# A change to a kernel

A Trainium2 kernel in raw Bass. Each change is traced through the code before it is run; then its result is given, and at the end why.

## The inputs

From the reference program:

~~~python
D_MODEL = 1024
BATCH = 1
SEQ = 1024
DEPTH = 1
DEC_BATCH = 8
DEC_SEQ = 4
PAST_LEN = 2048
PAGE_SIZE = 128
A_HEADS = 8
A_HD = 64
A_W = A_HEADS * A_HD
A_LORA_W = 64
A_LORA_A = 64
A_LORA_G = 128
LNX_EPS = 64e-5
L2_EPS = 1e-24
B_GROUPS = 4
B_GW = 128
B_W = B_GROUPS * B_GW
POOL_WINDOWS = (2, 4, 8, 16)
POOL_BUF = 15
C_HEADS = 8
C_HD = 64
C_W = C_HEADS * C_HD
C_KV = 2
C_HPG = C_HEADS // C_KV
C_KVW = C_KV * C_HD
CMP_BLOCK = 64
N_SEL = 16
WINDOW = 512
Q_BLOCK = 128
FORCE_SCORE = 1e4
NEG = -1e30
N_BUCKETS = 32
MAX_DIST = 128
N_MEM = 256
M_HEADS = 4
M_HD = 128
M_W = M_HEADS * M_HD
D_FF = 4 * D_MODEL
RMS_EPS = 1e-6
OFF_R = 0
OFF_WL = OFF_R + A_W
OFF_K = OFF_WL + A_LORA_W
OFF_V = OFF_K + A_W
OFF_AL = OFF_V + A_W
OFF_GL = OFF_AL + A_LORA_A
A_COLS = OFF_GL + A_LORA_G
OFF_POOL = A_COLS
OFF_Q = OFF_POOL + B_W
OFF_KV = OFF_Q + C_W
OFF_CG = OFF_KV + 6 * C_KVW
OFF_MG = OFF_CG + 3 * C_HEADS
N_IN = OFF_MG + 3 * D_MODEL
~~~

The reference program's inputs, by name, type and shape:

~~~text
x_prompt: float32 [1, 1024, 1024]
x_sample: float32 [8, 4, 1024]
state_rwkv: float32 [1, 8, 8, 64, 64]
state_shift: float32 [1, 8, 1792]
state_pool: float32 [1, 8, 15, 512]
cache_cmp_k: float32 [1, 160, 128, 2, 64]
cache_cmp_v: float32 [1, 160, 128, 2, 64]
cache_slc_k: float32 [1, 160, 128, 2, 64]
cache_slc_v: float32 [1, 160, 128, 2, 64]
cache_win_k: float32 [1, 8, 512, 2, 64]
cache_win_v: float32 [1, 8, 512, 2, 64]
cache_mem_k: float32 [1, 8, 256, 4, 128]
cache_mem_v: float32 [1, 8, 256, 4, 128]
page_table: int32 [8, 16]
mem_prompt: float32 [1, 256, 1024]
rel_bias: float32 [32, 8]
norm_mix_g: float32 [1, 1024]
w_in: float32 [1, 1024, 6680]
shift_mu: float32 [1, 1792]
rwkv_w0: float32 [1, 512]
rwkv_w2: float32 [1, 64, 512]
rwkv_a0: float32 [1, 512]
rwkv_a2: float32 [1, 64, 512]
rwkv_g2: float32 [1, 128, 512]
rwkv_kk: float32 [1, 512]
rwkv_ka: float32 [1, 512]
rwkv_rk: float32 [1, 8, 64]
rwkv_lnx_g: float32 [1, 512]
rwkv_lnx_b: float32 [1, 512]
pool_w: float32 [1, 4, 128, 128]
pool_scale: float32 [1, 512]
nsa_q_g: float32 [1, 64]
nsa_k_g: float32 [1, 3, 64]
w_br_a: float32 [1, 512, 1024]
w_br_b: float32 [1, 512, 1024]
w_br_c: float32 [1, 512, 1024]
w_out: float32 [1, 1024, 1024]
norm_memx_g: float32 [1, 1024]
norm_mem_g: float32 [1, 1024]
w_mq: float32 [1, 1024, 512]
w_mk: float32 [1, 1024, 512]
w_mv: float32 [1, 1024, 512]
mem_q_g: float32 [1, 128]
mem_k_g: float32 [1, 128]
w_mo: float32 [1, 512, 1024]
norm_ffn_g: float32 [1, 1024]
w_ff1: float32 [1, 1024, 4096]
w_ff2: float32 [1, 4096, 1024]
~~~

## The kernel

This version passes the check below. Parts that the changes do not touch are left out, as marked.

~~~python
from contextlib import ExitStack
import numpy as np
import concourse.bass as bass
from concourse import mybir
class Shared:
    pass
F32 = mybir.dt.float32
I32 = mybir.dt.int32
F32R = mybir.dt.float32r
ALU = mybir.AluOpType
ACT = mybir.ActivationFunctionType
AX = mybir.AxisListType
P = 128
D = 1024
KD = D // P
TP = 1024
DB, DT = 8, 4
TS = DB * DT
T = TP + TS
# ... lines 20 to 23 left out
NTI = TP // P
# ... lines 25 to 43 left out
B_R, B_K, B_V, B_WA, B_G, B_POOL, B_Q = 0, 4, 8, 12, 13, 14, 18
NSHIFT = 14
# ... lines 46 to 54 left out
def shape_constants():
    cols, sheets = {}, []
    def put(name, a):
        b = np.zeros((P, a.shape[1]), np.float32)
        b[:a.shape[0]] = a
        cols[name] = (sum(s.shape[1] for s in sheets), a.shape[1])
        sheets.append(b)
# ... lines 62 to 66 left out
    def chunk_masks(tag, n, levels, size):
        i, t = np.arange(n)[:, None], np.arange(n)[None, :]
        same = i // size == t // size
        put("strict" + tag, (same & (i < t)) * 1.0)
        put("incl" + tag, (same & (i <= t)) * 1.0)
        c = np.arange(32)[None, :]
        r = i % 32
        put("eye" + tag, (r == c) * 1.0)
        for l in range(levels):
# ... lines 76 to 83 stand in the diff
    put("edge", np.where(r[:, None] < r[None, :], 0.0, NEG))
    put("edgeT", np.where(r[None, :] < r[:, None], 0.0, NEG))
    put("own16", (r[:, None] // 16 == np.arange(8)[None, :]) * 1.0)
    put("rep16", (np.arange(16)[:, None] == r[None, :] % 16) * 1.0)
    m = np.zeros((P, 2))
    m[64, 0] = m[65, 1] = 1
    put("shiftrow", m)
    put("poolcnt", np.concatenate([np.repeat((1.0 / np.minimum(w, np.arange(16) + 1))[None], P, 0)
# ... lines 92 to 104 left out
    put("edgeS", np.where(np.arange(4)[None, :] <= t[:, None], NEG, 0.0))
    put("grp", (r[:, None] % 32 // 16 == np.arange(2)[None, :]) * 1.0)
    put("mhead", (r[:, None] % 32 // 4 == np.arange(4)[None, :]) * 1.0)
    put("heads4", ((r[:, None] // 16 == r[None, :] // 16) & (t[:, None] == t[None, :])) * 1.0)
    m = np.arange(-14, 16)
    put("cmask", (r[:, None] - 64 * m[None, :] - 63 >= 0) * 1.0)
    resident = sum(x.shape[1] for x in sheets)
# ... lines 112 to 118 stand in the diff
    ratio = np.log(np.maximum(n, 1) / 16) / np.log(8)
    bucket = np.where(n < 16, n, np.minimum(16 + (ratio * 16).astype(np.int64), 31))
    onehot = (bucket[None, :] == np.arange(32)[:, None]) & (dist >= 0)[None]
    onehot = np.concatenate([onehot, (dist < 0)[None]], 0)
    return cols, resident, np.concatenate(sheets, 1).astype(np.float32), keep.astype(np.float32), onehot.astype(np.float32)
CCOL, RESIDENT, SHEET, KEEP, ONEHOT = shape_constants()
def stage_load(nc, K):
    ctx = ExitStack()
    with ctx:
# ... lines 128 to 130 left out
        block = ctx.enter_context(nc.Block())
# ... lines 132 to 136 left out
        def _(e):
            e.dma_start(K.cst[:, :], K.d["sheet"][:, 0:RESIDENT]).then_inc(s_const, 16)
            e.dma_start(K.keep[:, :], K.d["keep"].partition_broadcast(P)).then_inc(s_const, 16)
# ... lines 140 to 176 left out
        def _(e):
            e.wait_ge(s_const, 48)
            ident = K.c("ident")
            e.wait_ge(s_prow, 16 * K.n_prow)
            e.transpose(K.ps[:, 4, 0:NPAR], prow[:, :], ident[0:NPAR, 0:NPAR]).then_inc(s_par, 1)
# ... lines 182 to 214 left out
def side_moves(block, K, name, moves):
    s_moved = K.sem(name + "_moved")
    @block.gpsimd
    def _(e):
        for dst, src in moves:
            e.dma_start(dst, src).then_inc(s_moved, 16)
        e.wait_ge(s_moved, 16 * len(moves))
def stage_rms(nc, K, name, src, hi, lo, gain, ntok, moves=()):
    nchunk = -(-ntok // NW)
    w = ntok // nchunk
    ctx = ExitStack()
# ... lines 226 to 228 left out
        block = ctx.enter_context(nc.Block())
# ... lines 230 to 276 left out
        def _(e):
            for m in range(nblk):
                e.activation(hi[:, m, :], src[:, m, :], ACT.Copy).then_inc(s_hi, 1)
        @block.vector
        def _(e):
            for m in range(nblk):
                e.wait_ge(s_hi, m + 1)
                e.tensor_tensor(lo[:, m, :], src[:, m, :], hi[:, m, :].bitcast(F32), ALU.subtract)
NRAW = 3
NSPL = 2
def weight_slots(nc, K, ctx, tag, kb, nraw=NRAW):
# ... lines 288 to 292 left out
    W.s_in = K.sems(tag + "_weights_in", nraw)
# ... lines 294 to 299 left out
    for src in pieces:
# ... lines 301 to 321 left out
def stage_proj_a(nc, K, xs, first, count, xh, xl, moves=()):
    ctx = ExitStack()
# ... lines 324 to 330 left out
        block = ctx.enter_context(nc.Block())
# ... lines 332 to 338 left out
        def _(e):
            for m in range(count):
                load_block(e, W, m, [K.d["w_in"][0, :, c0:c0 + w] for c0, w in BLOCKS[first + m]])
        @block.tensor
        def _(e):
            for m in range(count):
                e.wait_ge(W.s_lo, m + 1)
                if m >= 2:
                    e.wait_ge(s_raw, m - 1)
                product(e, K, W, m, xh, xl, 3 * (m % 2), range(KD)).then_inc(W.s_mm, 1)
# ... lines 349 to 398 left out
def stage_rwkv_prep(nc, K, xs, ld):
    KK, A, L = K.oA, K.oB, K.oC
    ctx = ExitStack()
    with ctx:
# ... lines 403 to 405 left out
        block = ctx.enter_context(nc.Block())
        s_w, s_th = K.sem("rw_lora_in"), K.sem("rw_tanh")
        s_z, s_sig = K.sem("rw_lora_product"), K.sem("rw_sigmoid")
# ... lines 409 to 411 left out
        def _(e):
            e.dma_start(w2[0:64, :], K.d["rwkv_w2"][0]).then_inc(s_w, 16)
            e.dma_start(w2[64:128, :], K.d["rwkv_a2"][0]).then_inc(s_w, 16)
        @block.scalar
        def _(e):
            e.activation(xs[0:64, B_WA, :], xs[0:64, B_WA, :], ACT.Tanh).then_inc(s_th, 1)
            for m in range(8):
                e.wait_ge(s_z, m + 1)
                dst = (ld if m < 4 else A)[:, m % 4, :].rearrange("p (c n) -> p c n", c=NC3)
# ... lines 421 to 475 left out
def stage_rwkv_scan(nc, K, xs, ld, tag, n, levels, nchunk, tbase, S0, mid):
    KK, B, L = K.oA, K.oB, K.oC
    sample = tag == "S"
    ctx = ExitStack()
    with ctx:
        C = 32
        FINE, COARSE = levels
        nb = n // C
        sb = lambda nm, sh: ctx.enter_context(nc.sbuf_tensor("sc" + tag + nm, sh, F32))
        D1, D2 = sb("D1", [P, 4, n]), sb("D2", [P, 4, n])
        EN = sb("EN", [P, 4, n])
        NB = min(2, nchunk)
        KtR2 = sb("KtR", [P, NB, 4, 2, n])
        Bt2, Kc2 = sb("Bt", [P, NB, 4, n]), sb("Kc", [P, NB, 4, n])
        fac = sb("fac", [P, NB, 4])
        BtT, KcT, VT = sb("BtT", [n, 512]), sb("KcT", [n, 512]), sb("VT", [n, 512])
        MT, RBT, NT, RKT = (sb(x, [n, 8, n]) for x in ("MT", "RBT", "NT", "RKT"))
        X, XT = (sb(x, [n, 8, C]) for x in ("X", "XT"))
        MD, Mn = sb("MD", [n, 8, C]), sb("Mn", [n, FINE, 8, C])
        T1 = sb("T1", [n, 8, 2 * C])
# ... lines 496 to 500 left out
        RH, SA = xs[0:n, B_WA, 0:512], xs[0:n, B_WA, 512:1024]
# ... lines 502 to 505 left out
        block = ctx.enter_context(nc.Block())
        sem = lambda nm: K.sem(f"sc{tag}_{nm}")
        s_d, s_e = sem("exponents"), sem("decays")
        s_prep = sem("operands")
        s_tr, s_trc = sem("turned"), sem("turned_copied")
        s_ab, s_msk = sem("scores"), sem("scores_masked")
        s_mn, s_t1, s_t1c, s_z, s_x = sem("level_masked"), sem("level_half"), sem("level_half_copied"), sem("level_step"), sem("inverse_updated")
        s_rh, s_rhc, s_sa, s_sac = sem("rhs"), sem("rhs_copied"), sem("corrections"), sem("corrections_copied")
        s_y, s_yc, s_st, s_stu = sem("outputs"), sem("outputs_copied"), sem("state_sum"), sem("state_updated")
        s_dg, s_md, s_zero = sem("blocks_unpacked"), sem("blocks_packed"), sem("inverse_zeroed")
        NST = FINE + COARSE
        ps = K.ps
        bank = lambda h: 2 * (h % 2) + h // 4
# ... lines 519 to 529 left out
        def _(e):
            def exponents(i):
                if sample:
                    e.tensor_copy(D1[:, :, :], L[:, :, tok(i)])
                else:
                    e.tensor_tensor(D1[:, :, :], L[:, :, tok(i)], mid_of(i), ALU.subtract)
                e.drain()
                e.tensor_tensor(D2[:, :, :], D1[:, :, :], ld[:, :, tok(i)], ALU.subtract).then_inc(s_d, 1)
# ... lines 538 to 556 left out
            for i in range(nchunk):
                KtR = KtR2[:, i % NB, :, :, :]
# ... lines 559 to 612 left out
                if sample:
                    e.drain()
                    bm = K.c("batch")[0:n, :].unsqueeze(2).to_broadcast([n, DB, 64])
                    for h in range(8):
# ... lines 617 to 621 left out
                        pp = 64 * (h % 2)
# ... lines 623 to 693 left out
        def _(e):
# ... lines 695 to 698 left out
            for i in range(nchunk):
# ... lines 700 to 702 left out
                for l in range(FINE):
                    e.tensor_tensor(Mn[:, l, :, :], MD[:, :, :], msk(f"lvl{l + 1}").to_broadcast([n, 8, C]),
                                    ALU.mult).then_inc(s_mn, 1)
        @block.tensor
        def _(e):
            ident = K.c("ident")
            for i in range(nchunk):
                e.wait_ge(s_prep, (2 if sample else 1) * (i + 1))
                KtR, Bt, Kc = KtR2[:, i % NB, :, :, :], Bt2[:, i % NB, :, :], Kc2[:, i % NB, :, :]
# ... lines 712 to 715 left out
                if i >= 1:
                    e.wait_ge(s_yc, i)
                for src, b0 in ((Bt, 0), (Kc, 4)):
                    if b0:
                        e.wait_ge(s_trc, 3 * i + 3)
                        if i >= 1:
                            e.wait_ge(s_stu, i)
                    for h in range(8):
                        pp = 64 * (h % 2)
                        e.matmul(ps[0:n, b0 + bank(h), 256 * pos(h):256 * pos(h) + 2 * n], src[pp:pp + 64, h // 2, :],
                                 KtR[pp:pp + 64, h // 2, :, :].rearrange("p z n -> p (z n)"), start=True, stop=True).then_inc(s_ab, 1)
                e.wait_ge(s_msk, 16 * i + 8)
                for h in range(8):
                    pp = 64 * (h % 2)
# ... lines 730 to 734 left out
                for l in range(NST):
                    if l < FINE:
                        e.wait_ge(s_mn, FINE * i + l + 1)
                    elif l == FINE + 1:
                        e.wait_ge(s_dg, i + 1)
                    for z in range(2):
# ... lines 741 to 753 left out
                        mm.then_inc(s_t1, 1)
                    for z in range(2):
# ... lines 756 to 773 left out
                        mm.then_inc(s_z, 1)
                e.wait_ge(s_x, 2 * (NST + 1) * (i + 1))
                e.wait_ge(s_msk, 16 * i + 16)
                for h in range(8):
                    pp, hh = 64 * (h % 2), h // 2
# ... lines 779 to 785 left out
                mm.then_inc(s_rh, 1)
                e.wait_ge(s_rhc, i + 1)
# ... lines 788 to 790 left out
                mm.then_inc(s_sa, 1)
                e.wait_ge(s_sac, i + 1)
                for h in range(8):
                    pp, hh = 64 * (h % 2), h // 2
# ... lines 795 to 802 left out
                mm.then_inc(s_y, 1)
                if sample:
                    for h in range(8):
                        pp = 64 * (h % 2)
                        e.wait_ge(s_sac, h + 2)
                        o = ps[pp:pp + 64, 4 + h % 2, :]
                        e.matmul(o, BtT[:, 64 * h:64 * h + 64], SAB[:, 0, :, :].rearrange("p b d -> p (b d)"), start=True, stop=False)
                        e.matmul(o, KcT[:, 64 * h:64 * h + 64], SAB[:, 1, :, :].rearrange("p b d -> p (b d)"), start=False, stop=True).then_inc(s_st, 1)
                else:
                    for h in range(8):
                        pp, hh = 64 * (h % 2), h // 2
                        o = ps[pp:pp + 64, 4, 64 * hh:64 * hh + 64]
# ... lines 815 to 820 stand in the diff
    nm = f"st{tag}{'i' if src is not None else 'o'}"
    with ctx:
        rows = ctx.enter_context(nc.sbuf_tensor(nm + "rows", [64, nb, 8, 64], F32))
        low = ctx.enter_context(nc.sbuf_tensor(nm + "low", [64, nb, 8, 64], F32)) if outs is not None else None
        block = ctx.enter_context(nc.Block())
        s_in, s_t, s_c = K.sem(nm + "_in"), K.sem(nm + "_turned"), K.sem(nm + "_copied")
        s_low, s_out = K.sem(nm + "_lowered"), K.out_sem(nm + "_stored")
        st4 = S0 if tag == "S" else S0[:, :, :].unsqueeze(2)
        if src is not None:
            @block.sync
            def _(e):
                e.dma_start(rows[:, :, :, :], src.rearrange("b h i j -> i b h j")).then_inc(s_in, 16)
            @block.tensor
            def _(e):
                e.wait_ge(s_in, 16)
# ... lines 836 to 842 left out
            def _(e):
                for b in range(nb):
                    e.wait_ge(s_t, b + 1)
                    for z in range(2):
                        e.tensor_copy(st4[64 * z:64 * z + 64, :, b, :],
                                      K.ps[0:64, b % 2, :].rearrange("p (c z d) -> p c z d", z=2, d=64)[:, :, z, :])
                    e.drain().then_inc(s_c, 1)
        else:
# ... lines 851 to 869 left out
            def _(e):
                e.wait_ge(s_c, nb)
                e.dma_start(outs.rearrange("b h i j -> i b h j"), rows[:, :, :, :]).then_inc(s_out, 16)
                e.wait_ge(s_out, 16)
def stage_rwkv_out(nc, K, xs):
    Y = K.oA
    ctx = ExitStack()
    with ctx:
# ... lines 878 to 882 left out
        block = ctx.enter_context(nc.Block())
# ... lines 884 to 887 left out
        bank = lambda z: K.ps[:, 3 * z:3 * z + 3, 0:NW]
        @block.sync
        def _(e):
            e.dma_start(g2[:, :], K.d["rwkv_g2"][0]).then_inc(s_w, 16)
            e.dma_start(spread[:, :], head_map(K, "H")).then_inc(s_w, 16)
        @block.scalar
        def _(e):
            e.activation(xs[:, B_G, :], xs[:, B_G, :], ACT.Sigmoid).then_inc(s_sg, 1)
# ... lines 896 to 972 left out
        def _(e):
            for dst, src in moves:
                e.dma_start(dst, src).then_inc(s_moved, 16)
            e.wait_ge(s_moved, 16 * len(moves))
def stage_tail_rows(nc, K, rows):
    ctx = ExitStack()
    with ctx:
        block = ctx.enter_context(nc.Block())
        s_t, s_c, s_out = K.sem("tail_turned"), K.sem("tail_copied"), K.out_sem("tail_stored")
        @block.tensor
        def _(e):
            for b in range(B_Q):
                mm = e.transpose(K.ps[0:TAIL, b // 4, P * (b % 4):P * (b % 4) + P], K.utail[:, b, :], K.c("ident"))
            mm.then_inc(s_t, 1)
        @block.vector
        def _(e):
            e.wait_ge(s_t, 1)
            e.tensor_copy(rows[:, :, :].rearrange("p b n -> p (b n)"),
                          K.ps[0:TAIL, 0:5, :].rearrange("p a n -> p (a n)")[:, 0:B_Q * P]).then_inc(s_c, 1)
        pieces = [(b, at, c0, w) for b in range(NSHIFT) for at, (c0, w) in zip((0, 64), BLOCKS[b])]
        K.tail_stores = 2 * len(pieces) + 2 + DB
        @block.sync
        def _(e):
            e.dma_start(K.d["s_state_pool"][0, :, 0:15 - DT, :], K.d["state_pool"][0, :, DT:15, :]).then_inc(s_out, 16)
            e.wait_ge(s_c, 1)
            for b, at, c0, w in pieces:
                e.dma_start(K.d["p_state_shift"][0, :, c0:c0 + w], rows[14:15, b, at:at + w]).then_inc(s_out, 16)
# ... lines 1000 to 1008 left out
def stage_pool(nc, K, up):
    ctx = ExitStack()
    with ctx:
        sb = lambda nm, sh: ctx.enter_context(nc.sbuf_tensor("po_" + nm, sh, F32))
        srow = sb("state", [DB * 15, 512])
# ... lines 1014 to 1017 left out
        block = ctx.enter_context(nc.Block())
        s_in, s_t, s_cp, s_c2 = K.sem("po_in"), K.sem("po_turned"), K.sem("po_extended"), K.sem("po_state_copied")
        s_d, s_z, s_w = K.sem("po_differences"), K.sem("po_mapped"), K.sem("po_scaled")
        @block.sync
        def _(e):
            e.dma_start(srow[:, :], K.d["state_pool"][0].rearrange("b t n -> (b t) n")).then_inc(s_in, 16)
            e.dma_start(pw[:, :, :], K.d["pool_w"][0].rearrange("g c n -> c g n")).then_inc(s_in, 16)
# ... lines 1025 to 1076 left out
    ctx = ExitStack()
# ... lines 1078 to 1081 left out
        block = ctx.enter_context(nc.Block())
        s_map = K.sem(name + "_map_in")
        @block.sync
        def _(e):
            e.dma_start(spread[:, :], head_map(K, heads)).then_inc(s_map, 16)
# ... lines 1087 to 1090 left out
        def _(e):
            for c in range(4):
                if c >= 2:
                    e.wait_ge(s_sum, c - 1)
                e.activation(sq[:, c % 2, :], q[:, c, :], ACT.Square).then_inc(s_sq, 1)
            e.wait_ge(s_me, 1)
            e.activation(rt[:, :], rt[:, :], ACT.Sqrt).then_inc(s_rt, 1)
# ... lines 1098 to 1127 left out
    ctx = ExitStack()
# ... lines 1129 to 1132 left out
        block = ctx.enter_context(nc.Block())
        s_in, s_hi, s_lo, s_mm, s_cp = K.sems("kv_w_in", 2), K.sem("kv_high"), K.sem("kv_low"), K.sem("kv_product"), K.sem("kv_copied")
# ... lines 1135 to 1137 left out
        def _(e):
            for q in range(8):
                z, k = q // 4, 2 * (q % 4)
                if q >= 2:
                    e.wait_ge(s_lo, q - 1)
                e.dma_start(raw[:, q % 2, :, :], K.d["w_in"][0, P * k:P * k + 2 * P, OFF_KV + HW * z:OFF_KV + HW * z + HW]
                            .rearrange("(k p) n -> p k n", p=P)).then_inc(s_in[q % 2], 16)
# ... lines 1145 to 1175 left out
        def _(e):
            for q in range(8):
                e.wait_ge(s_hi, q + 1)
                k = 2 * (q % 4)
                e.tensor_tensor(wl[:, k:k + 2, :], raw[:, q % 2, :, :], wh[:, k:k + 2, :].bitcast(F32), ALU.subtract).then_inc(s_lo, 1)
def stage_kv_norm(nc, K, kvt):
    ctx = ExitStack()
# ... lines 1183 to 1186 left out
        block = ctx.enter_context(nc.Block())
        s_g = K.sem("kv_gain_in")
        names = ("cmp_k", "cmp_v", "slc_k", "slc_v", "win_k", "win_v")
        K.kv_stores = 6 + 4 + 2 + 2 * DB
        s_v, s_r, s_k, s_out = K.sem("kv_mean"), K.sem("kv_rooted"), K.sem("kv_normed"), K.out_sem("kv_stored")
# ... lines 1192 to 1240 left out
    ctx = ExitStack()
# ... lines 1242 to 1245 left out
        block = ctx.enter_context(nc.Block())
        s_in, s_ms, s_mm, s_c, s_d, s_t, s_fl = (K.sem("bi_" + x) for x in (
            "in", "neg_set", "spread", "copied", "stored", "tiles_in", "tiles_flipped"))
# ... lines 1249 to 1262 left out
        def _(e):
            e.wait_ge(s_d, 16)
            v = K.bvec.tensor
            for h in range(8):
                e.dma_start(cb[:, h, :], bass.AP(tensor=v, offset=h * BVL + REV + 63 - 64 * 14 - P + 1, ap=[[1, P], [64, 30]]),
                            allow_slow_non_contiguous=True).then_inc(s_t, 16)
# ... lines 1269 to 1290 left out
    ctx = ExitStack()
# ... lines 1292 to 1295 left out
        block = ctx.enter_context(nc.Block())
# ... lines 1297 to 1325 left out
        def _(e):
            e.memset(va[:, :, :, :, 64:65], 1.0)
            for z in range(2):
                e.tensor_copy(va[:, z, :, :, 0:64], kvt[:, 0:NTI, 384 + 256 * z:512 + 256 * z].rearrange("p i (g d) -> p i g d", g=2))
# ... lines 1330 to 1376 left out
def stage_nsa_prompt(nc, K, qT, kvt, kcd, va, vbd, kh, kl, near, nearT, cb):
# ... lines 1378 to 1420 left out
    ctx = ExitStack()
    with ctx:
        sb = lambda nm, sh, d=F32: ctx.enter_context(nc.sbuf_tensor("np_" + nm, sh, d))
# ... lines 1424 to 1428 left out
        mx, nm = sb("maxes", [P, 2, 4, 2, 3]), sb("negmax", [P, 2, 4, 2])
        co = sb("coef", [P, 2, 4])
        sc, cT = sb("cmp_scores", [P, 8, 16]), sb("cmpT", [P, 2, P])
        cm, cs = sb("cmp_max", [P, 8]), sb("cmp_sum", [P, 8])
        block = ctx.enter_context(nc.Block())
# ... lines 1434 to 1439 left out
        def _(e):
            ident = K.c("ident")
            done = {"turn": 0, "shift": 0}
            def look(u, c):
                i, g = units[u]
                form, a, pieces = looks(u)[c]
                C = cbase[u] + c
# ... lines 1447 to 1543 left out
        def _(e):
# ... lines 1545 to 1550 left out
            def see(u, c):
                i, g = units[u]
                form, a, pieces = looks(u)[c]
                C = cbase[u] + c
# ... lines 1555 to 1735 left out
        def _(e):
            e.wait_ge(K.out_sem("kv_stored"), 16 * K.kv_stores)
            e.wait_ge(K.out_sem("tail_stored"), 16 * K.tail_stores)
# ... lines 1739 to 1745 left out
        def _(e):
            v = K.bvec.tensor
            for t in range(DT):
                r = slice(t, P, DT)
                e.dma_start(bias[r, 0:SS], bass.AP(tensor=v, offset=REV - PAST - t, ap=[[0, 4], [BVL, 8], [1, SS]])).then_inc(s_b, 16)
                e.dma_start(bias[r, SS:SS + SWN], bass.AP(tensor=v, offset=REV - 512 - t, ap=[[0, 4], [BVL, 8], [1, SWN]])).then_inc(s_b, 16)
# ... lines 1752 to 1779 left out
        s_in = K.sem("pi_pages_in")
        @block.sync
        def _(e):
            for b in range(DB):
                e.dma_start(pages[:, b:b + 1], bass.AP(tensor=K.d["page_table"].tensor, offset=NPG * b, ap=[[1, NPG], [0, 8], [1, 1]]),
                            allow_slow_non_contiguous=True).then_inc(s_in, 16)
        @block.vector
        def _(e):
            e.wait_ge(s_in, 16 * DB)
            e.tensor_scalar(idx[:, :], pages[:, :], 8.0, K.c("eighth"), ALU.mult, ALU.add)
def gather(e, dst, cache, idx, b):
    rows = cache[0].rearrange("g (e s) h d -> (g e) (s h d)", s=SLOTS)
    return e.indirect_dma_start(dst, None, rows, bass.IndirectOffsetOnAxis(ap=idx[:, b:b + 1], axis=0))
def stage_sample_scores(nc, K, Qbd, bias, S, vcb, ksn, kwn, idx, KT):
    ctx = ExitStack()
    with ctx:
        sb = lambda nm, sh: ctx.enter_context(nc.sbuf_tensor("ss_" + nm, sh, F32))
# ... lines 1797 to 1799 left out
        block = ctx.enter_context(nc.Block())
        s_c, s_k, s_wk = (K.sems("ss_" + x, 2) for x in ("means_in", "keys_in", "window_in"))
        s_t, s_tc = K.sem("ss_turned"), K.sem("ss_turned_copied")
# ... lines 1803 to 1819 left out
        def _(e):
            for b in range(DB):
                if b >= 2:
                    e.wait_ge(s_t, NTG * (b - 1))
                e.dma_start(wk[:, b % 2, :, :], K.d["cache_win_k"][0, b].rearrange("(i p) g d -> p i (g d)", p=P)).then_inc(s_wk[b % 2], 16)
# ... lines 1825 to 1924 left out
    ctx = ExitStack()
    with ctx:
        sb = lambda nm, sh: ctx.enter_context(nc.sbuf_tensor("sx_" + nm, sh, F32))
        nm, sm, rc = sb("negmax", [P, 2, 3]), sb("sums", [P, 2, 3]), sb("rec", [P, 2, 3])
        pc, sc, s1, s2 = sb("pc", [P, SCM]), sb("score", [P, 33]), sb("left", [P, 33]), sb("left2", [P, 33])
        m1, m2 = sb("top", [P, 8]), sb("top2", [P, 8])
        block = ctx.enter_context(nc.Block())
# ... lines 1932 to 1972 left out
        def _(e):
            for q in range(2):
                for n, z in enumerate((2, 1, 0)):
                    lo, hi = RNG[z]
                    e.wait_ge(s_mx, 3 * q + n + 1)
                    e.activation(S[:, q, lo:hi], S[:, q, lo:hi], ACT.Exp, bias=nm[:, q, z:z + 1], accum_out=sm[:, q, z:z + 1])
                    e.drain().then_inc(s_ex, 1)
        @block.tensor
        def _(e):
            for q in range(2):
                e.wait_ge(s_pc, q + 1)
                e.matmul(K.ps[:, q, 0:SCM], K.c("heads4"), pc[:, :], start=True, stop=True).then_inc(s_sc, 1)
def stage_sample_values(nc, K, S, coef, vcb, vnew, idx):
    ctx = ExitStack()
    NB4 = 20
    with ctx:
        sb = lambda nm, sh: ctx.enter_context(nc.sbuf_tensor("sv_" + nm, sh, F32))
# ... lines 1990 to 1994 left out
        block = ctx.enter_context(nc.Block())
        s_pgs, s_wv = K.sems("sv_pages_in", 3), K.sems("sv_window_in", 2)
        s_t, s_tc, s_used, s_o, s_oc, s_ot, s_fin = (K.sem("sv_" + x) for x in (
            "turned", "turned_copied", "values_used", "values", "combined", "out_turned", "out_copied"))
        @block.gpsimd
        def _(e):
            for b in range(DB):
                if b >= 3:
                    e.wait_ge(s_used, b - 2)
                gather(e, sv[:, b % 3, :], K.d["cache_slc_v"], idx, b).then_inc(s_pgs[b % 3], 16)
        @block.sync
        def _(e):
            for b in range(DB):
                if b >= 2:
                    e.wait_ge(s_used, b - 1)
                e.dma_start(wv[:, b % 2, :, :], K.d["cache_win_v"][0, b].rearrange("(i p) g d -> p i (g d)", p=P)).then_inc(s_wv[b % 2], 16)
# ... lines 2011 to 2082 left out
    ctx = ExitStack()
# ... lines 2084 to 2087 left out
        block = ctx.enter_context(nc.Block())
        s_bin = K.sems("me_branch_in", 2)
        s_b, s_sg, s_h = K.sem("me_branch_product"), K.sem("me_gate_sigmoid"), K.sem("me_weighted")
# ... lines 2091 to 2144 left out
    ctx = ExitStack()
    with ctx:
        W = weight_slots(nc, K, ctx, tag, kb)
        block = ctx.enter_context(nc.Block())
        s_out = K.sem(tag + "_taken")
        c3 = lambda ap: ap.rearrange("p (c n) -> p c n", c=NC3)
        bank = lambda m: K.ps[:, 3 * (m % 2):3 * (m % 2) + 3, 0:NW]
        @block.sync
        def _(e):
            for m in range(nblk):
                load_block(e, W, m, [w(m)])
        @block.tensor
        def _(e):
            for m in range(nblk):
                e.wait_ge(W.s_lo, m + 1)
                if m >= 2:
                    e.wait_ge(s_out, m - 1)
                product(e, K, W, m, rh, rl, 3 * (m % 2), range(kb)).then_inc(W.s_mm, 1)
        @block.scalar
        def _(e):
            for m in range(nblk):
                high_block(e, W, m, m // NRAW + 1)
# ... lines 2167 to 2178 left out
def stage_ffn(nc, K, xh, xl, x):
# ... lines 2180 to 2191 left out
    ctx = ExitStack()
    with ctx:
        W = weight_slots(nc, K, ctx, "ff", KD)
        hh = ctx.enter_context(nc.sbuf_tensor("ff_hidden_high", [P, RING, T], F32R))
        hl = ctx.enter_context(nc.sbuf_tensor("ff_hidden_low", [P, RING, T], F32R))
        act = ctx.enter_context(nc.sbuf_tensor("ff_act", [P, 2, T], F32))
        block = ctx.enter_context(nc.Block())
# ... lines 2199 to 2201 left out
        bank = lambda n: K.ps[:, 3 * (n % 2):3 * (n % 2) + 3, 0:NW]
# ... lines 2203 to 2280 left out
    ctx = ExitStack()
    with ctx:
        rows = ctx.enter_context(nc.sbuf_tensor("ml_rows", [P, 2, D], F32))
        block = ctx.enter_context(nc.Block())
        s_in, s_t, s_c = K.sem("ml_in"), K.sem("ml_turned"), K.sem("ml_copied")
        @block.sync
        def _(e):
            e.dma_start(rows[:, :, :], K.d["mem_prompt"][0].rearrange("(i p) d -> p i d", p=P)).then_inc(s_in, 16)
        @block.tensor
        def _(e):
            e.wait_ge(s_in, 16)
            for i in range(2):
                for k in range(KD):
                    mm = e.transpose(K.ps[:, 2 * i + k // 4, P * (k % 4):P * (k % 4) + P], rows[:, i, P * k:P * k + P], K.c("ident"))
                mm.then_inc(s_t, 1)
        @block.vector
        def _(e):
            for i in range(2):
                e.wait_ge(s_t, i + 1)
                for z in range(2):
                    e.tensor_copy(mT[:, 4 * z:4 * z + 4, P * i:P * i + P], K.ps[:, 2 * i + z, :].rearrange("p (k n) -> p k n", k=4))
def stage_mem_kv(nc, K, mh, ml, mkT, mv):
    ctx = ExitStack()
    with ctx:
        sb = lambda nm, sh: ctx.enter_context(nc.sbuf_tensor("mk_" + nm, sh, F32))
# ... lines 2306 to 2309 left out
        block = ctx.enter_context(nc.Block())
        s_in, s_g, s_mm, s_c, s_v, s_r, s_k, s_t, s_hi, s_lo = (K.sem("mk_" + x) for x in (
            "w_in", "gain_in", "product", "copied", "mean", "rooted", "normed", "turned", "high", "low"))
        s_out = K.out_sem("mk_stored")
# ... lines 2314 to 2369 left out
def stage_mem_prompt(nc, K, q, mkT, mv, o):
    SC = P ** -0.5
    ctx = ExitStack()
    with ctx:
        sb = lambda nm, sh: ctx.enter_context(nc.sbuf_tensor("mp_" + nm, sh, F32))
        Pr = sb("probs", [P, 2, 4, 256])
        nm, sm = sb("negmax", [P, 2, 4]), sb("sums", [P, 2, 4])
        PT = sb("probsT", [P, 8, P])
        block = ctx.enter_context(nc.Block())
        s_s, s_mx, s_ex, s_pr, s_t, s_tc, s_o, s_oc = (K.sem("mp_" + x) for x in (
# ... lines 2380 to 2383 left out
        def _(e):
            def scores(i):
# ... lines 2386 to 2442 left out
def stage_mem_sample(nc, K, q, o):
    SC = P ** -0.5
    ctx = ExitStack()
    with ctx:
        sb = lambda nm, sh: ctx.enter_context(nc.sbuf_tensor("ms_" + nm, sh, F32))
        kb, vb = sb("k", [P, 2, 2, 512]), sb("v", [P, DB, 2, 512])
        KT = sb("KT", [P, 2, 1024])
        Q = sb("Q", [P, 4, DB, 32])
        Pr, PT = sb("probs", [P, 256]), sb("probsT", [P, 2, P])
        nm, sm = sb("negmax", [P, 1]), sb("sums", [P, 1])
        o1 = sb("o1", [P, P])
        block = ctx.enter_context(nc.Block())
        s_k, s_v = K.sems("ms_keys_in", 2), K.sem("ms_values_in")
        s_q, s_t, s_tc, s_s, s_mx, s_ex, s_pr, s_pt, s_ptc, s_o, s_oc, s_ot, s_oe = (K.sem("ms_" + x) for x in (
# ... lines 2457 to 2468 left out
        def _(e):
            ident = K.c("ident")
# ... lines 2471 to 2542 left out
def stage_store(nc, K, x):
    ctx = ExitStack()
    with ctx:
        rows = ctx.enter_context(nc.sbuf_tensor("so_rows", [P, 3, D], F32))
        block = ctx.enter_context(nc.Block())
        s_t, s_a, s_v = K.sem("so_turned"), K.sem("so_copied_act"), K.sem("so_copied_dve")
        s_out = [K.out_sem(f"so_stored{z}") for z in range(3)]
# ... lines 2550 to 2560 left out
        def _(e):
            for i in range(NTI + 1):
                n = P if i < NTI else TS
                e.wait_ge(s_t, i + 1)
                if i >= 3:
                    e.wait_ge(s_out[i % 3], 16 * (i // 3))
                e.activation(rows[0:n, i % 3, 0:512], K.ps[0:n, 2 * (i % 2), :], ACT.Copy).then_inc(s_a, 1)
        @block.vector
        def _(e):
            for i in range(NTI + 1):
                n = P if i < NTI else TS
                e.wait_ge(s_t, i + 1)
                if i >= 3:
                    e.wait_ge(s_out[i % 3], 16 * (i // 3))
                e.tensor_copy(rows[0:n, i % 3, 512:1024], K.ps[0:n, 2 * (i % 2) + 1, :]).then_inc(s_v, 1)
        @block.sync
        def _(e):
            for i in range(NTI + 1):
                e.wait_ge(s_a, i + 1)
                e.wait_ge(s_v, i + 1)
                if i < NTI:
                    e.dma_start(K.d["y_prompt"][0, P * i:P * i + P, :], rows[:, i % 3, :]).then_inc(s_out[i % 3], 16)
                else:
                    e.dma_start(K.d["y_sample"].rearrange("b t d -> (b t) d"), rows[0:TS, i % 3, :]).then_inc(s_out[i % 3], 16)
            for z in range(3):
                e.wait_ge(s_out[z], 48)
# ... lines 2587 to 2589 left out
        def _(e):
            e.memset(tile[:, :, :], 0.0)
def build(nc, aps):
    with ExitStack() as ctx:
# ... lines 2594 to 2598 left out
        def sem(name):
            K.live.append(nc.alloc_semaphore(name))
            return K.live[-1]
# ... lines 2602 to 2628 left out
        flat = lambda t: t[:, :, :].rearrange("p k n -> p (k n)")
        with nc.sbuf_tensor("keep", [P, T], F32) as K.keep, nc.sbuf_tensor("xs", [P, NSHIFT, T], F32) as xs:
            xh, xl = on_slab("xn_h", 0, KD, F32R), on_slab("xn_l", KD, KD, F32R)
            with nc.sbuf_tensor("xT", [P, KD, T], F32) as K.xT:
                stage_load(nc, K)
                stage_rms(nc, K, "mix", K.xT, xh, xl, "norm_mix_g", T, ((K.x_dram, flat(K.xT)),))
            stage_proj_a(nc, K, xs, 0, NSHIFT, xh, xl, ((K.xh_dram, flat(xh)), (K.xl_dram, flat(xl))))
            ld = on_slab("ld", 12, 4)
# ... lines 2637 to 2643 stand in the diff
                stage_rwkv_scan(nc, K, xs, ld, "S", TS, (1, 0), 1, TP, stS, None)
                stage_rwkv_states(nc, K, "S", stS, None, K.d["s_state_rwkv"][0])
            stage_rwkv_out(nc, K, xs)
        reuse_semaphores()
        with ExitStack() as c1:
            s1 = lambda name, shape: c1.enter_context(nc.sbuf_tensor(name, shape, F32))
            kvt = s1("kvt", [P, NTI + 1, KVG])
# ... lines 2651 to 2693 left out
        with nc.sbuf_tensor("h_h", [P, KD, T], F32R) as hh, nc.sbuf_tensor("h_l", [P, KD, T], F32R) as hl:
# ... lines 2695 to 2752 left out
~~~

## The check

Each version is built for the chip and then run in the instruction-level simulator with its race detector on. The run must end, and the outputs must be finite and agree with the reference within bounds. A version can fail by a data race, a semaphore race, a deadlock, NaN or inf, wrong values, a read of memory that it has not written, or a refusal by the build. The simulator fills memory that was never written with NaN and refuses most reads of bytes that still belong to an earlier tile.

## Change 1, to the kernel above

~~~diff
--- before.py
+++ after.py
@@ -76,8 +76,14 @@
             s = 1 << l
             put(f"lvl{l}" + tag, ((r // (2 * s) == c // (2 * s)) & (c // s % 2 == 1) & (r // s % 2 == 0)) * 1.0)
         put("low0" + tag, ((c // 2 == r // 2) & (r % 2 == 1) & (c % 2 == 0)) * 1.0)
-    chunk_masks("P", 128, 5, 128)
     chunk_masks("S", TS, 2, DT)
+    i, t = r[:, None] % 64, np.arange(64)[None, :]
+    put("pairQ", np.concatenate([(i < t) * 1.0, (i <= t) * 1.0], 1))
+    put("eyeQ", (i == t) * 1.0)
+    for l in range(6):
+        s = 1 << l
+        put(f"lvl{l}Q", ((i // (2 * s) == t // (2 * s)) & (t // s % 2 == 1) & (i // s % 2 == 0)) * 1.0)
+    put("low0Q", ((t // 2 == i // 2) & (i % 2 == 1) & (t % 2 == 0)) * 1.0)
     i = np.arange(TS)
     put("batch", (i[:, None] // DT == np.arange(DB)[None, :]) * 1.0)
     put("batchcol", np.repeat(np.kron(np.eye(DB), np.ones((1, DT))).reshape(1, -1), P, 0))
@@ -112,7 +118,7 @@
     for name, m in late:
         put(name, m)
     keep = np.ones((1, T))
-    keep[0, 0:TP:P] = 0
+    keep[0, 0:TP:64] = 0
     keep[0, TP:T:DT] = 0
     dist = REV - np.arange(BVL)
     n = np.maximum(dist, 0)
@@ -815,6 +821,329 @@
                         e.matmul(o, BtT[:, 64 * h:64 * h + 64], SA[:, 64 * h:64 * h + 64], start=True, stop=False)
                         mm = e.matmul(o, KcT[:, 64 * h:64 * h + 64], VT[:, 64 * h:64 * h + 64], start=False, stop=True)
                     mm.then_inc(s_st, 1)
+def stage_rwkv_prompt(nc, K, xs, ld, S0):
+    KK, B, L = K.oA, K.oB, K.oC
+    n, LV = 64, 5
+    NCH = TP // n
+    ctx = ExitStack()
+    with ctx:
+        sb = lambda nm, sh: ctx.enter_context(nc.sbuf_tensor("rs_" + nm, sh, F32))
+        D1, D2, EN = sb("D1", [P, 4, 2 * n]), sb("D2", [P, 4, 2 * n]), sb("EN", [P, 4, 2 * n])
+        KtR = sb("KtR", [P, 3, 4, 2, 2 * n])
+        Bt, Kc = sb("Bt", [P, 2, 4, 2 * n]), sb("Kc", [P, 2, 4, 2 * n])
+        fac = sb("fac", [P, 4, NCH])
+        BK, VT = sb("BtT_KcT", [P, 3, 2, 4, n]), sb("VT", [P, 3, 4, n])
+        MR, NR = sb("M_RB", [P, 3, 4, 2, n]), sb("N_RK", [P, 3, 4, 2, n])
+        XX = sb("X_XT", [P, 2, 2, 4, n])
+        Mn = sb("Mn", [P, 2, LV, 4, n])
+        T1, RH, SA, S1 = sb("T1", [P, 4, n]), sb("RH", [P, 4, n]), sb("SA", [P, 4, n]), sb("S1", [P, 4, n])
+        block = ctx.enter_context(nc.Block())
+        sem = lambda nm: K.sem("rs_" + nm)
+        s_d, s_e, s_prep, s_fd, s_f = sem("exponents"), sem("decays"), sem("operands"), sem("chunk_decay"), sem("chunk_factor")
+        s_t1, s_bt, s_t2, s_vt = sem("BK_turned"), sem("BK_copied"), sem("V_turned"), sem("V_copied")
+        s_sb, s_mb, s_sk, s_mk = sem("B_scores"), sem("B_masked"), sem("K_scores"), sem("K_masked")
+        s_mp, s_mn, s_xi, s_xu = sem("XT_begun"), sem("level_masked"), sem("X_begun"), sem("X_updated")
+        s_h, s_tc, s_z = sem("level_half"), sem("level_half_copied"), sem("level_step")
+        s_rh, s_rhc, s_sa, s_sac = sem("rhs"), sem("rhs_copied"), sem("corrections"), sem("corrections_copied")
+        s_st, s_stu, s_y, s_yc = sem("state_sum"), sem("state_updated"), sem("outputs"), sem("outputs_copied")
+        ps = K.ps
+        states = (S0, S1)
+        heads = [(64 * (h % 2), h // 2) for h in range(8)]
+        def quarter(b, z):
+            return ps[:, b, 256 * z:256 * z + 256].rearrange("p (h c) -> p h c", h=4)
+        @block.tensor
+        def _(e):
+            ident = K.c("ident")
+            def turn_operands(c):
+                e.wait_ge(s_prep, c // 2 + 1)
+                if c >= 1:
+                    e.wait_ge(s_vt, c)
+                    e.wait_ge(s_xi, c)
+                cs = slice(n * (c % 2), n * (c % 2) + n)
+                for z, src in enumerate((Bt, Kc)):
+                    for pp, hp in heads:
+                        mm = e.matmul(ps[pp:pp + 64, 2, 256 * z + n * hp:256 * z + n * hp + n], src[pp:pp + 64, c // 2 % 2, hp, cs],
+                                      ident[pp:pp + 64, pp:pp + 64], start=True, stop=True)
+                mm.then_inc(s_t1, 1)
+            def scores(c, src, s_out):
+                cs = slice(n * (c % 2), n * (c % 2) + n)
+                for pp, hp in heads:
+                    mm = e.matmul(ps[pp:pp + 64, 3, 128 * hp:128 * hp + 128], src[pp:pp + 64, c // 2 % 2, hp, cs],
+                                  KtR[pp:pp + 64, c // 2 % 3, hp, :, cs], start=True, stop=True)
+                mm.then_inc(s_out, 1)
+            def turn_values(c):
+                e.wait_ge(s_bt, c + 1)
+                cs = slice(n * (c % 2), n * (c % 2) + n)
+                for pp, hp in heads:
+                    e.matmul(ps[pp:pp + 64, 2, n * hp:n * hp + n], xs[pp:pp + 64, B_V + hp, n * c:n * c + n], ident[pp:pp + 64, pp:pp + 64],
+                             start=True, stop=True)
+                for pp, hp in heads:
+                    mm = e.matmul(ps[pp:pp + 64, 2, 256 + n * hp:256 + n * hp + n], KtR[pp:pp + 64, c // 2 % 3, hp, 0, cs],
+                                  Bt[pp:pp + 64, c // 2 % 2, hp, cs], start=True, stop=True)
+                mm.then_inc(s_t2, 1)
+            def level_half(c, l):
+                if l == 0:
+                    e.wait_ge(s_xi, c + 1)
+                    if c >= 1:
+                        e.wait_ge(s_xu, LV * c)
+                        e.wait_ge(s_tc, LV * c)
+                else:
+                    e.wait_ge(s_xu, LV * c + l)
+                e.wait_ge(s_mn, LV * c + l + 1)
+                for pp, hp in heads:
+                    mm = e.matmul(ps[pp:pp + 64, 0, n * hp:n * hp + n], Mn[pp:pp + 64, c % 2, l, hp, :], XX[pp:pp + 64, c % 2, 0, hp, :],
+                                  start=True, stop=True)
+                mm.then_inc(s_h, 1)
+            def level_step(c, l):
+                e.wait_ge(s_tc, LV * c + l + 1)
+                for pp, hp in heads:
+                    if l < LV - 1:
+                        e.matmul(ps[pp:pp + 64, 1, n * hp:n * hp + n], XX[pp:pp + 64, c % 2, 1, hp, :], T1[pp:pp + 64, hp, :], start=True, stop=True)
+                    mm = e.matmul(ps[pp:pp + 64, 1, 256 + n * hp:256 + n * hp + n], T1[pp:pp + 64, hp, :], XX[pp:pp + 64, c % 2, 1, hp, :],
+                                  start=True, stop=True)
+                mm.then_inc(s_z, 1)
+            def rhs(c):
+                e.wait_ge(s_vt, c + 1)
+                e.wait_ge(s_mk, c + 1)
+                if c >= 1:
+                    e.wait_ge(s_yc, c)
+                    e.wait_ge(s_stu, c)
+                cs = slice(n * (c % 2), n * (c % 2) + n)
+                for pp, hp in heads:
+                    o = ps[pp:pp + 64, 4, n * hp:n * hp + n]
+                    e.matmul(o, NR[pp:pp + 64, c % 3, hp, 0, :], VT[pp:pp + 64, c % 3, hp, :], start=True, stop=False)
+                    mm = e.matmul(o, KtR[pp:pp + 64, c // 2 % 3, hp, 0, cs], states[c % 2][pp:pp + 64, hp, :], start=False, stop=True)
+                mm.then_inc(s_rh, 1)
+            def corrections(c):
+                e.wait_ge(s_rhc, c + 1)
+                e.wait_ge(s_xu, LV * c + LV)
+                for pp, hp in heads:
+                    mm = e.matmul(ps[pp:pp + 64, 4, 256 + n * hp:256 + n * hp + n], XX[pp:pp + 64, c % 2, 1, hp, :], RH[pp:pp + 64, hp, :],
+                                  start=True, stop=True)
+                mm.then_inc(s_sa, 1)
+            def state(c):
+                e.wait_ge(s_sac, c + 1)
+                for pp, hp in heads:
+                    o = ps[pp:pp + 64, 5, n * hp:n * hp + n]
+                    e.matmul(o, BK[pp:pp + 64, c % 3, 1, hp, :], VT[pp:pp + 64, c % 3, hp, :], start=True, stop=False)
+                    mm = e.matmul(o, BK[pp:pp + 64, c % 3, 0, hp, :], SA[pp:pp + 64, hp, :], start=False, stop=True)
+                mm.then_inc(s_st, 1)
+            def outputs(c):
+                cs = slice(n * (c % 2), n * (c % 2) + n)
+                for pp, hp in heads:
+                    o = ps[pp:pp + 64, 4, n * hp:n * hp + n]
+                    e.matmul(o, states[c % 2][pp:pp + 64, hp, :], KtR[pp:pp + 64, c // 2 % 3, hp, 1, cs], start=True, stop=False)
+                    e.matmul(o, VT[pp:pp + 64, c % 3, hp, :], NR[pp:pp + 64, c % 3, hp, 1, :], start=False, stop=False)
+                    mm = e.matmul(o, SA[pp:pp + 64, hp, :], MR[pp:pp + 64, c % 3, hp, 1, :], start=False, stop=True)
+                mm.then_inc(s_y, 1)
+            for s in range(-1, NCH + 1):
+                level, chain, begin = 0 <= s < NCH, s >= 1, s + 1 < NCH
+                if level:
+                    level_half(s, 0)
+                if begin:
+                    turn_operands(s + 1)
+                if chain:
+                    rhs(s - 1)
+                if level:
+                    level_step(s, 0)
+                if begin:
+                    if s >= 0:
+                        e.wait_ge(s_mk, s + 1)
+                    scores(s + 1, Bt, s_sb)
+                if level:
+                    level_half(s, 1)
+                if chain:
+                    corrections(s - 1)
+                if level:
+                    level_step(s, 1)
+                if begin:
+                    turn_values(s + 1)
+                if level:
+                    level_half(s, 2)
+                if chain:
+                    state(s - 1)
+                if level:
+                    level_step(s, 2)
+                if begin:
+                    e.wait_ge(s_mb, s + 2)
+                    scores(s + 1, Kc, s_sk)
+                if level:
+                    level_half(s, 3)
+                if chain:
+                    outputs(s - 1)
+                if level:
+                    level_step(s, 3)
+                    level_half(s, 4)
+                    level_step(s, 4)
+        @block.vector
+        def _(e):
+            both = lambda nm: K.c(nm).unsqueeze(1)
+            def exponents(p):
+                ts = slice(2 * n * p, 2 * n * p + 2 * n)
+                mid = L[:, :, 2 * n * p + n // 2 - 1:2 * n * p + 2 * n:n]
+                if p >= 1:
+                    e.wait_ge(s_prep, p)
+                for q in range(4):
+                    mm = e.tensor_tensor(D1[:, q, :].rearrange("p (z t) -> p z t", z=2), L[:, q, ts].rearrange("p (z t) -> p z t", z=2),
+                                         mid[:, q, :].unsqueeze(2).to_broadcast([P, 2, n]), ALU.subtract)
+                e.drain()
+                e.tensor_tensor(D2[:, :, :], D1[:, :, :], ld[:, :, ts], ALU.subtract).then_inc(s_d, 1)
+            def operands(p):
+                ts = slice(2 * n * p, 2 * n * p + 2 * n)
+                e.wait_ge(s_e, p + 1)
+                if p >= 3:
+                    e.wait_ge(s_y, 2 * p - 4)
+                if p >= 2:
+                    e.wait_ge(s_sk, 2 * p - 2)
+                    e.wait_ge(s_t2, 2 * p - 2)
+                e.tensor_tensor(KtR[:, p % 3, :, 0, :], KK[:, :, ts], D2[:, :, :], ALU.mult)
+                e.tensor_tensor(KtR[:, p % 3, :, 1, :], xs[:, B_R:B_R + 4, ts], D1[:, :, :], ALU.mult)
+                e.tensor_tensor(Bt[:, p % 2, :, :], B[:, :, ts], EN[:, :, :], ALU.mult)
+                e.tensor_tensor(Kc[:, p % 2, :, :], xs[:, B_K:B_K + 4, ts], EN[:, :, :], ALU.mult)
+                e.drain().then_inc(s_prep, 1)
+            def mask_scores(c, dst, s_in, s_out):
+                e.wait_ge(s_in, c + 1)
+                if c >= 3:
+                    e.wait_ge(s_y, c - 2)
+                e.scalar_tensor_tensor(dst[:, c % 3, :, :, :].rearrange("p h z c -> p h (z c)"), ps[:, 3, :].rearrange("p (h c) -> p h c", h=4), 3e38,
+                                       both("pairQ").to_broadcast([P, 4, 2 * n]), ALU.min, ALU.mult).then_inc(s_out, 1)
+            def begin_inverse(c):
+                b = c % 2
+                e.wait_ge(s_vt, c + 1)
+                if c >= 2:
+                    e.wait_ge(s_sa, c - 1)
+                e.scalar_tensor_tensor(XX[:, b, 0, :, :], quarter(2, 1), 3e38, both("low0Q").to_broadcast([P, 4, n]), ALU.min, ALU.mult)
+                e.wait_ge(s_mp, c + 1)
+                e.drain()
+                x = XX[:, b, :, :, :].rearrange("p z h c -> p (z h) c")
+                e.tensor_tensor(x, both("eyeQ").to_broadcast([P, 8, n]), x, ALU.subtract).then_inc(s_xi, 1)
+            def update(c, l):
+                b = c % 2
+                e.wait_ge(s_z, LV * c + l + 1)
+                if l < LV - 1:
+                    x = XX[:, b, :, :, :].rearrange("p z h c -> p (z h c)")
+                    e.tensor_tensor(x, x, ps[:, 1, :], ALU.subtract).then_inc(s_xu, 1)
+                else:
+                    x = XX[:, b, 1, :, :]
+                    e.tensor_tensor(x, x, quarter(1, 1), ALU.subtract).then_inc(s_xu, 1)
+                e.drain()
+            def copy_corrections(c):
+                e.wait_ge(s_sa, c + 1)
+                if c >= 1:
+                    e.wait_ge(s_y, c)
+                e.tensor_copy(SA[:, :, :], quarter(4, 1)).then_inc(s_sac, 1)
+            def update_state(c):
+                old, new = states[c % 2], states[(c + 1) % 2]
+                e.wait_ge(s_st, c + 1)
+                if c >= 1:
+                    e.wait_ge(s_y, c)
+                else:
+                    e.wait_ge(s_f, 1)
+                e.tensor_tensor(new[:, :, :], old[:, :, :], quarter(5, 0), ALU.add)
+                e.drain()
+                e.tensor_tensor(new[:, :, :], new[:, :, :], fac[:, :, c:c + 1].to_broadcast([P, 4, n]), ALU.mult).then_inc(s_stu, 1)
+            exponents(0)
+            e.tensor_tensor(fac[:, :, :], L[:, :, n - 1:TP:n], L[:, :, n // 2 - 1:TP:n], ALU.subtract)
+            e.drain()
+            e.tensor_tensor(fac[:, :, 0:NCH - 1], fac[:, :, 0:NCH - 1], L[:, :, n + n // 2 - 1:TP:n], ALU.add)
+            e.drain().then_inc(s_fd, 1)
+            operands(0)
+            for s in range(-1, NCH + 1):
+                level, chain, begin = 0 <= s < NCH, s >= 1, s + 1 < NCH
+                pair = s // 2 + 1 if s >= 0 and s % 2 == 0 and s // 2 + 1 < NCH // 2 else None
+                if pair is not None:
+                    exponents(pair)
+                if level:
+                    update(s, 0)
+                if begin:
+                    mask_scores(s + 1, MR, s_sb, s_mb)
+                if level:
+                    update(s, 1)
+                if chain:
+                    copy_corrections(s - 1)
+                if level:
+                    update(s, 2)
+                if chain:
+                    update_state(s - 1)
+                if begin:
+                    mask_scores(s + 1, NR, s_sk, s_mk)
+                if level:
+                    update(s, 3)
+                if begin:
+                    begin_inverse(s + 1)
+                if pair is not None:
+                    operands(pair)
+                if level:
+                    update(s, 4)
+        @block.scalar
+        def _(e):
+            def decays(p):
+                e.wait_ge(s_d, p + 1)
+                e.activation(EN[:, :, :], D1[:, :, :], ACT.Exp, scale=-1.0)
+                e.drain()
+                e.activation(D1[:, :, :], D1[:, :, :], ACT.Exp)
+                e.activation(D2[:, :, :], D2[:, :, :], ACT.Exp)
+                e.drain().then_inc(s_e, 1)
+            def copy_half(c, l):
+                e.wait_ge(s_h, LV * c + l + 1)
+                if LV * c + l >= 1:
+                    e.wait_ge(s_z, LV * c + l)
+                e.activation(T1[:, :, :], quarter(0, 0), ACT.Copy).then_inc(s_tc, 1)
+            def copy_operands(c):
+                e.wait_ge(s_t1, c + 1)
+                if c >= 3:
+                    e.wait_ge(s_st, c - 2)
+                e.activation(BK[:, c % 3, :, :, :].rearrange("p z h c -> p (z h c)"), ps[:, 2, :], ACT.Copy).then_inc(s_bt, 1)
+            def copy_values(c):
+                e.wait_ge(s_t2, c + 1)
+                if c >= 3:
+                    e.wait_ge(s_y, c - 2)
+                e.activation(VT[:, c % 3, :, :], quarter(2, 0), ACT.Copy).then_inc(s_vt, 1)
+            def copy_rhs(c):
+                e.wait_ge(s_rh, c + 1)
+                if c >= 1:
+                    e.wait_ge(s_sa, c)
+                e.activation(RH[:, :, :], quarter(4, 0), ACT.Copy, scale=-1.0).then_inc(s_rhc, 1)
+            def copy_outputs(c):
+                e.wait_ge(s_y, c + 1)
+                e.activation(KK[:, :, n * c:n * c + n], quarter(4, 0), ACT.Copy).then_inc(s_yc, 1)
+            decays(0)
+            e.wait_ge(s_fd, 1)
+            e.activation(fac[:, :, :], fac[:, :, :], ACT.Exp).then_inc(s_f, 1)
+            for s in range(-1, NCH + 1):
+                level, chain, begin = 0 <= s < NCH, s >= 1, s + 1 < NCH
+                if level:
+                    copy_half(s, 0)
+                if begin:
+                    copy_operands(s + 1)
+                if chain:
+                    copy_rhs(s - 1)
+                if level:
+                    copy_half(s, 1)
+                if begin:
+                    copy_values(s + 1)
+                if level:
+                    copy_half(s, 2)
+                if s >= 0 and s % 2 == 0 and s // 2 + 1 < NCH // 2:
+                    decays(s // 2 + 1)
+                if level:
+                    copy_half(s, 3)
+                if chain:
+                    copy_outputs(s - 1)
+                if level:
+                    copy_half(s, 4)
+        @block.gpsimd
+        def _(e):
+            for c in range(NCH):
+                b = c % 2
+                e.wait_ge(s_mb, c + 1)
+                if c >= 2:
+                    e.wait_ge(s_sa, c - 1)
+                    e.wait_ge(s_h, LV * (c - 1))
+                e.tensor_tensor(XX[:, b, 1, :, :], MR[:, c % 3, :, 0, :], K.c("lvl0Q").unsqueeze(1).to_broadcast([P, 4, n]), ALU.mult).then_inc(s_mp, 1)
+                for l in range(LV):
+                    e.tensor_tensor(Mn[:, b, l, :, :], MR[:, c % 3, :, 0, :], K.c(f"lvl{l + 1}Q").unsqueeze(1).to_broadcast([P, 4, n]),
+                                    ALU.mult).then_inc(s_mn, 1)
 def stage_rwkv_states(nc, K, tag, S0, src, outs):
     nb = DB if tag == "S" else 1
     ctx = ExitStack()
@@ -2637,7 +2966,7 @@
             stage_rwkv_prep(nc, K, xs, ld)
             with nc.sbuf_tensor("stP", [P, 4, 64], F32) as stP:
                 stage_zero(nc, stP)
-                stage_rwkv_scan(nc, K, xs, ld, "P", 128, (4, 2), NTI, 0, stP, 63)
+                stage_rwkv_prompt(nc, K, xs, ld, stP)
                 stage_rwkv_states(nc, K, "P", stP, None, K.d["p_state_rwkv"][0])
             with nc.sbuf_tensor("stS", [P, 4, DB, 64], F32) as stS:
                 stage_rwkv_states(nc, K, "S", stS, K.d["state_rwkv"][0], None)
~~~

### Trace

1. Hunks in order.
 - Constants: the "P" masks go; pairQ (128 columns), eyeQ (64), lvl0Q to lvl5Q (6×64) and low0Q (64) come in. `i` and `t` are assigned in the outer function.
 - `keep`: zeros every 64 prompt tokens instead of 128.
 - New `stage_rwkv_prompt`: 16 chunks of 64, 28 semaphores, PSUM banks 0 to 5, rotating SBUF slots, five engines.
 - Call: replaces the "P" scan; the final state is expected in stP.

2. Constants. Lines 76–83 are all in the diff and do not define `r`, yet line 84 uses `r[:, None]`, so the outer `r` comes from lines 62–66, before the new use. `t` is used later by "edgeS" and "heads4"; could the new (1, 64) `t` reach them? Their definition is in an omitted line (62–66 or 92–104), so this stays undecided. pairQ is 128×128, strict half then inclusive half, rows modulo 64, which suits heads stacked at partitions 0 and 64.

3. Decay algebra. With resets every 64, `mid` is L at positions 31 and 95 of a pair, shape [P,4,2]. fac takes columns 63, 127, … (16), 31, 95, … (16) and adds 95, …, 991 (15 into 0:15). The state is kept multiplied by exp(mid): K·exp(L−ld−mid) restores it, Bt carries exp(mid−L), and the factor exp(end − mid + next mid) hands it on. The last chunk gets no next mid, so the true state results. Chunk 0 starts from zero, so needs no factor.

4. Inverse algebra. `turn_values` puts M[t,s] in bank 2's right half; low0Q keeps odd row, even column, and X = I − that. Pool builds MT·lvl0Q and the same subtract gives XT. `level_half` yields Mn^T X = M_l X; `level_step` yields X·T1 and T1^T·XT, its transpose. Flat ps[:,1,:] is in (z h c) order, as XX. Masks lvl1 to lvl5 plus the start make six levels for 64. At l=4 only XT is formed, and `corrections` reads only XT.

5. First trips for deadlock, s=−1. PE: `turn_operands(0)` needs s_prep 1, from `operands(0)`, which needs s_e 1. B scores, then `turn_values(0)` needs s_bt 1 from ACT; K scores need s_mb 1. DVE masks both, and `begin_inverse(0)` needs s_vt 1 and s_mp 1 (Pool after s_mb 1). All are supplied.

6. s=0. DVE `exponents(1)` needs s_prep 1. PE `level_half(0,0)` needs s_xi 1 and s_mn 1; `turn_operands(1)` s_prep 1, s_vt 1, s_xi 1. ACT runs copy_half 0, operands, copy_half 1, values, copy_half 2, then `decays(1)` on s_d 2, already given. `begin_inverse(1)` comes after update 3, `operands(1)` after that, update 4 last; PE `level_half(0,4)` needs only s_xu 4. No cycle.

7. s=1. `corrections(0)` precedes `level_step(1,1)` on PE; DVE runs update(1,1), then `copy_corrections(0)`. `state(0)` needs s_sac 1, and sits before level_step(1,2), while DVE's copy sits before update(1,2). `outputs(0)` follows level_half 3; ACT copies it before copy_half(1,4). `rhs(1)` in s=2 needs s_yc 1 and s_stu 1. Pool at c=2 needs s_sa 1 and s_h 5, both early in s=1 or sooner. Fits. Last trip s=16: only the chain of chunk 15; its state goes to states[16 % 2] = S0, which the store reads.

8. PSUM, bank by bank. Bank 0: a half is rewritten only after s_xu, which follows s_z, which follows s_tc; l=0 waits s_tc 5c itself. Bank 1: step l follows `level_half` l, which waited for update l−1. Bank 2: `turn_operands(c)` waits s_vt c and s_xi c; `turn_values` waits s_bt c+1. Could ACT read the left half while DVE reads the right? `begin_inverse` opens with `e.wait_ge(s_vt, c + 1)`, so the reads are serial. Bank 3: s_mk and s_mb alternate. Bank 4: rhs, s_rhc, corrections, s_sac, outputs, s_yc. Bank 5: `rhs(c)` waits s_stu c before `state(c)`.

9. Row tiles. Heads alternate input rows 0–63 and 64–127 into one bank. The Trainium skill's PSUM page reports collisions for different row tiles in one bank × quadrant; here the output is at the same `pp`, so quadrants differ, and that same page measured different quadrants clean between engines. The vendor's note it quotes is stricter about row tiles and one bank, so a small risk remains. Accumulation: each head's start-to-stop group finishes before the next start in its quadrants, so cleared bits do no harm.

10. Slot reuse. KtR, p=3: `s_y` ≥ 2, chunks 0 and 1 finished. Bt/Kc, p=2: s_sk and s_t2 ≥ 2. BK, c=3: s_st 1. VT, MR, NR, c=3: s_y 1. MR is also read by Pool; outputs(0) follows s_xu 5, which rests on s_mn 5. XX: DVE waits s_sa c−1; Pool waits that and s_h 5(c−1). SA and the old state wait s_y c; RH waits s_sa c; T1 waits s_z. D1, D2 and EN: `exponents` waits s_prep p, set by a drain.

11. Same-engine reads after writes. D1 to D2, XX start to subtract, fac's two steps and the state's two steps each have `e.drain()`; each update ends in one. On ACT, EN and D1 are drained too.

12. In-place output: KK chunk c is overwritten only after `outputs(c)`, long after `operands` read that pair.

13. Operand legality. The K-scores moving operand is [64, 2, 64] with stride 128 against a 128-wide output: element counts agree; whether the builder wants equal shapes is not shown. Every DVE instruction takes one PSUM input at most. Pool touches SBUF only.

14. Space: the named tensors add 16704 floats, 66816 bytes. xs is 59136 and keep 4224; the slab, the rest of the constants and utail are not fully printed, so no total can be formed. The masks grow by 640−480 = 160 columns.

15. Weighing. No certain fault was found. Residual risks are space, the clobbered `t` and the moving-operand shape, all at the build. The riskiest new access is bank 2 shared by PE, ACT and DVE, closed by `e.wait_ge(s_vt, c + 1)` and `e.wait_ge(s_xi, c)`. The forecast is a pass.

Verdict before the run: it passes the check (chance of passing: 77 in 100).

### Result

The version passed the check. It also gave the right result on a Trainium2 chip.

## Why change 1 passed

A near version failed with a data race:

~~~text
PsumBankConflict: PSUM bank conflict (core 0): DVE READ(ps) and the earlier Activation READ(ps) both use PSUM bank 2, partitions 0-31, and nothing orders them: the earlier instruction is Activation instruction #157 and engine DVE is only synchronized with Activation instructions through #156.
Prior Instruction I-6734 : ACT Activation wait:S[rs_V_turned]>=1 out=[dt.float32@rs_VT_set:[[768, 128], [1, 256]]] in=[dt.float32@ps_set+1024:[[4096, 128], [1, 256]], 0, 1, 0] func=ActivationFunctionType.Copy  update:S[rs_V_copied]++1
[cut]
~~~

From that version to this one:

~~~diff
--- before.py
+++ after.py
@@ -1010,5 +1010,5 @@
             def begin_inverse(c):
                 b = c % 2
-                e.wait_ge(s_t2, c + 1)
+                e.wait_ge(s_vt, c + 1)
                 if c >= 2:
                     e.wait_ge(s_sa, c - 1)
~~~

The riskiest spot is PSUM bank 2. `turn_values(c)` fills both halves and releases them with one increment, `mm.then_inc(s_t2, 1)`. ACT then reads the left half (`quarter(2, 0)`) into VT, and DVE reads the right half (`quarter(2, 1)`) in `begin_inverse`. The halves are disjoint columns, but the PSUM page of the Trainium skill counts two engines in one bank × quadrant as a collision, reads against reads included.

This version puts the reads in series: ACT's copy increments `s_vt`, and `begin_inverse` starts with `e.wait_ge(s_vt, c + 1)`. The near version had `e.wait_ge(s_t2, c + 1)` there, the same increment that `copy_values` waits for. Its message names a DVE read and Activation #157 in bank 2, partitions 0-31. It prints the Activation instruction as the copy into `rs_VT_set` waiting for `S[rs_V_turned]>=1`, which is chunk 0. The DVE instruction is not printed; the masked read in `begin_inverse` is the likely one, since its wait is the only line that differs.

The other end is closed too: `turn_operands` waits for `s_vt` and `s_xi` at `c` before PE writes bank 2 again.

The trace in hindsight. Step 1 is wrong in one count: the new stage has blocks for four engines (PE, DVE, ACT and Pool), not five. Step 6 says that `level_half(0,4)` needs only s_xu 4; it also waits for s_mn 5, which Pool gives after s_mb 1. Neither slip bears on the verdict. Step 8 decided it: it asked whether ACT and DVE could read bank 2 at once and closed that with the very wait by which the near version differs. The recounts agree: 28 semaphores, 16704 floats or 66816 bytes, masks 640 − 480 = 160 columns, fac slices of 16, 16 and 15. Step 2 (the reassigned `t`) and step 14 (space) stopped at left-out lines, and step 13 at an unprinted builder rule on operand shape; the pass settles all three for this version. On step 9's row-tile doubt, the right result on the chip shows no harm in that run.

To carry over. When one PE increment releases two halves of a PSUM bank to ACT and DVE, check that the second reader waits for the first reader's completion rather than for the PE, even though both only read and touch disjoint columns.
